# Start-up phase of the hybrid attention block: new load order and priorities, and the first two modulation groups reduced on the tensor engine

A Trainium2 kernel in Tile, reviewed for correctness before it was run.

## The reference

~~~python
import jax, jax.numpy as jnp
from jax import lax
import numpy as np
D_MODEL = 1024
BATCH = 1
SEQ = 1024
DEPTH = 1
HEAD_DIM = 64
A_Q_HEADS = 8
A_KV_HEADS = 2
A_GROUP = A_Q_HEADS // A_KV_HEADS
A_WINDOW = 128
B_HEADS = 8
B_BRANCHES = ((128, 1), (512, 4), (2048, 16))
ROT_DIM = HEAD_DIM // 4
ROPE_THETA = 500000.0
D_FF = 4 * D_MODEL
A_Q_W = A_Q_HEADS * HEAD_DIM
A_KV_W = A_KV_HEADS * HEAD_DIM
B_W = B_HEADS * HEAD_DIM
MIX_W = A_Q_W + B_W
IN_W = A_Q_W + 2 * A_KV_W + 3 * B_W
N_MOD = 6
BLOCK = 128
EPS = 1e-6
NEG_INF = -1e30
kernel_name = 'hybrid_swa_sink_dilated_sqrelu_block'
def rms_norm(x, g):
    xf = x.astype(jnp.float32)
    y = xf * lax.rsqrt(jnp.mean(xf * xf, axis=-1, keepdims=True) + EPS)
    return (y * g.astype(jnp.float32)).astype(x.dtype)
def partial_rope(x, cos, sin):
    half = ROT_DIM // 2
    x1 = x[..., :half].astype(jnp.float32)
    x2 = x[..., half:ROT_DIM].astype(jnp.float32)
    rot = jnp.concatenate([x1 * cos - x2 * sin, x2 * cos + x1 * sin], axis=-1).astype(x.dtype)
    return jnp.concatenate([rot, x[..., ROT_DIM:]], axis=-1)
def banded_attention(q, k, v, max_dist, sink=None, return_lse=False):
    n, seq_len, hk, g, dh = q.shape
    blk = min(BLOCK, seq_len)
    nb = -(-seq_len // blk)
    lp = nb * blk
    pad = lp - seq_len
    if pad:
        q = jnp.pad(q, ((0, 0), (0, pad), (0, 0), (0, 0), (0, 0)))
        k = jnp.pad(k, ((0, 0), (0, pad), (0, 0), (0, 0)))
        v = jnp.pad(v, ((0, 0), (0, pad), (0, 0), (0, 0)))
    qb = q.reshape(n, nb, blk, hk, g, dh)
    kb = k.reshape(n, nb, blk, hk, dh)
    vb = v.reshape(n, nb, blk, hk, dh)
    kcat = jnp.concatenate([jnp.pad(kb, ((0, 0), (1, 0), (0, 0), (0, 0), (0, 0)))[:, :nb], kb], axis=2)
    vcat = jnp.concatenate([jnp.pad(vb, ((0, 0), (1, 0), (0, 0), (0, 0), (0, 0)))[:, :nb], vb], axis=2)
    s = jnp.einsum('ncqhgd,nckhd->nhgcqk', qb, kcat,
                   preferred_element_type=jnp.float32) * (1.0 / float(np.sqrt(dh)))
    blocks = jnp.arange(nb)[:, None, None]
    qpos = blocks * blk + jnp.arange(blk)[None, :, None]
    kpos = (blocks - 1) * blk + jnp.arange(2 * blk)[None, None, :]
    dist = qpos - kpos
    valid = (dist >= 0) & (dist <= max_dist) & (kpos >= 0)
    s = jnp.where(valid, s, NEG_INF)
    m = jnp.max(s, axis=-1, keepdims=True)
    if sink is not None:
        sk = sink.astype(jnp.float32).reshape(hk, g)[None, :, :, None, None, None]
        m = jnp.maximum(m, sk)
        p = jnp.exp(s - m)
        denom = jnp.sum(p, axis=-1, keepdims=True) + jnp.exp(sk - m)
    else:
        p = jnp.exp(s - m)
        denom = jnp.sum(p, axis=-1, keepdims=True)
    o = jnp.einsum('nhgcqk,nckhd->ncqhgd', p / denom, vcat.astype(jnp.float32))
    o = o.reshape(n, lp, hk, g, dh)[:, :seq_len]
    if return_lse:
        lse = (m + jnp.log(denom))[..., 0]
        lse = lse.transpose(0, 3, 4, 1, 2).reshape(n, lp, hk, g)[:, :seq_len]
        return o, lse
    return o
def dilated_mixture_attention(q, k, v):
    b, s, h, dh = q.shape
    outs, lses = [], []
    for window, d in B_BRANCHES:
        sub = s // d
        def to_sub(t):
            return t.reshape(b, sub, d, h, dh).transpose(0, 2, 1, 3, 4).reshape(b * d, sub, h, dh)
        o, lse = banded_attention(to_sub(q)[:, :, :, None, :], to_sub(k), to_sub(v),
                                  window // d, return_lse=True)
        outs.append(o[:, :, :, 0].reshape(b, d, sub, h, dh).transpose(0, 2, 1, 3, 4).reshape(b, s, h, dh))
        lses.append(lse[..., 0].reshape(b, d, sub, h).transpose(0, 2, 1, 3).reshape(b, s, h))
    w = jax.nn.softmax(jnp.stack(lses, axis=0), axis=0)
    return jnp.sum(w[..., None] * jnp.stack(outs, axis=0), axis=0)
def setup_inputs(seed: int = 0) -> dict:
    key = jax.random.key(seed)
    ks = jax.random.split(key, 17)
    f32 = jnp.float32
    def gain(k, n):
        return 1.0 + 0.05 * jax.random.normal(k, (DEPTH, n), f32)
    x = jax.random.normal(ks[0], (BATCH, SEQ, D_MODEL), f32)
    c = jax.random.normal(ks[1], (BATCH, D_MODEL), f32)
    offsets = jax.random.randint(ks[2], (BATCH, 1), 0, 1024, dtype=jnp.int32)
    positions = offsets + jnp.arange(SEQ, dtype=jnp.int32)[None, :]
    w_ada = jax.random.normal(ks[3], (DEPTH, D_MODEL, N_MOD * D_MODEL), f32) * D_MODEL ** -0.5
    b_ada = 0.02 * jax.random.normal(ks[4], (DEPTH, N_MOD * D_MODEL), f32)
    g_attn_pre = gain(ks[5], D_MODEL)
    g_attn_post = gain(ks[6], D_MODEL)
    w_in = jax.random.normal(ks[7], (DEPTH, D_MODEL, IN_W), f32) * D_MODEL ** -0.5
    sink_a = jax.random.normal(ks[8], (DEPTH, A_Q_HEADS), f32)
    g_mix_a = gain(ks[9], A_Q_W)
    g_mix_b = gain(ks[10], B_W)
    w_out = jax.random.normal(ks[11], (DEPTH, MIX_W, D_MODEL), f32) * MIX_W ** -0.5
    g_mlp_pre = gain(ks[12], D_MODEL)
    g_mlp_post = gain(ks[13], D_MODEL)
    w_up = jax.random.normal(ks[14], (DEPTH, D_MODEL, D_FF), f32) * D_MODEL ** -0.5
    w_down = jax.random.normal(ks[15], (DEPTH, D_FF, D_MODEL), f32) * D_FF ** -0.5
    return {'x': x, 'c': c, 'positions': positions, 'w_ada': w_ada, 'b_ada': b_ada,
            'g_attn_pre': g_attn_pre, 'g_attn_post': g_attn_post, 'w_in': w_in,
            'sink_a': sink_a, 'g_mix_a': g_mix_a, 'g_mix_b': g_mix_b, 'w_out': w_out,
            'g_mlp_pre': g_mlp_pre, 'g_mlp_post': g_mlp_post, 'w_up': w_up, 'w_down': w_down}
def reference(x, c, positions, w_ada, b_ada, g_attn_pre, g_attn_post, w_in, sink_a,
              g_mix_a, g_mix_b, w_out, g_mlp_pre, g_mlp_post, w_up, w_down):
    b, s, _ = x.shape
    inv_freq = ROPE_THETA ** (-jnp.arange(0, ROT_DIM, 2, dtype=jnp.float32) / ROT_DIM)
    ang = positions.astype(jnp.float32)[..., None] * inv_freq
    cos = jnp.cos(ang)[:, :, None, :]
    sin = jnp.sin(ang)[:, :, None, :]
    cond = jax.nn.silu(c)
    o1 = A_Q_W
    o2 = o1 + A_KV_W
    o3 = o2 + A_KV_W
    o4 = o3 + B_W
    o5 = o4 + B_W
    for l in range(DEPTH):
        mod = (cond @ w_ada[l] + b_ada[l]).astype(x.dtype)
        sh_a, sc_a, gt_a, sh_m, sc_m, gt_m = [m[:, None, :] for m in jnp.split(mod, N_MOD, axis=-1)]
        h = rms_norm(x, g_attn_pre[l]) * (1 + sc_a) + sh_a
        proj = h @ w_in[l]
        qa = partial_rope(proj[..., :o1].reshape(b, s, A_Q_HEADS, HEAD_DIM), cos, sin)
        ka = partial_rope(proj[..., o1:o2].reshape(b, s, A_KV_HEADS, HEAD_DIM), cos, sin)
        va = proj[..., o2:o3].reshape(b, s, A_KV_HEADS, HEAD_DIM)
        qb = partial_rope(proj[..., o3:o4].reshape(b, s, B_HEADS, HEAD_DIM), cos, sin)
        kb = partial_rope(proj[..., o4:o5].reshape(b, s, B_HEADS, HEAD_DIM), cos, sin)
        vb = proj[..., o5:].reshape(b, s, B_HEADS, HEAD_DIM)
        oa = banded_attention(qa.reshape(b, s, A_KV_HEADS, A_GROUP, HEAD_DIM), ka, va,
                              A_WINDOW - 1, sink=sink_a[l])
        oa = oa.reshape(b, s, A_Q_W).astype(x.dtype)
        ob = dilated_mixture_attention(qb, kb, vb).reshape(b, s, B_W).astype(x.dtype)
        mixed = jnp.concatenate([rms_norm(oa, g_mix_a[l]), rms_norm(ob, g_mix_b[l])], axis=-1)
        y = mixed @ w_out[l]
        x = x + gt_a * rms_norm(y, g_attn_post[l])
        h = rms_norm(x, g_mlp_pre[l]) * (1 + sc_m) + sh_m
        y = jnp.square(jax.nn.relu(h @ w_up[l])) @ w_down[l]
        x = x + gt_m * rms_norm(y, g_mlp_post[l])
    return x
_drawn_inputs = setup_inputs
def setup_inputs(seed=0):
    import zlib
    import numpy as np
    out = dict(_drawn_inputs(seed))
    spreads = {}
    factors = {'sink_a': 8.0, 'g_mix_a': 2.867, 'g_mix_b': 3.076}
    for name, (base, spread) in spreads.items():
        noise = np.random.default_rng([zlib.crc32(name.encode()), seed]).standard_normal(out[name].shape)
        drawn = base * np.exp(spread * noise) if base else spread * noise
        out[name] = __import__('jax').numpy.asarray(drawn.astype(out[name].dtype))
    for name, factor in factors.items():
        out[name] = (out[name] * factor).astype(out[name].dtype)
    return out
~~~

## The kernel before

This version passed the check below.

Parts that the change does not touch are left out, as marked.

~~~python
from contextlib import ExitStack
from functools import partial
import numpy as np
import concourse.bass as bass
import concourse.tile as tile
from concourse import mybir
from concourse._compat import with_exitstack
F32 = mybir.dt.float32
F32R = mybir.dt.float32r
I32 = mybir.dt.int32
BF16 = mybir.dt.bfloat16
AF = mybir.ActivationFunctionType
ALU = mybir.AluOpType
PSUM = bass.MemoryType.PSUM
DRAM = bass.MemoryType.DRAM
P = 128
D = 1024
S = 1024
KC = D // P
TB = S // P
FF = 4096
EPS = 1e-6
BIG = 1e30
INV_FREQ = [1.0, 0.1939227432012558, 0.03760603070259094, 0.007292664609849453,
# ... lines 25 to 34 left out
TWO_PI = 2.0 * np.pi
COARSE = _split_const(np.longdouble(TWO_PI) * 4096 + np.longdouble(2.4492935982947064e-16) * 4096, 15, 7, 8)
FINE = _split_const(np.longdouble(TWO_PI) + np.longdouble(2.4492935982947064e-16), 3, 12, 4)
ROUND = float(3 << 22)
_INS = ["x", "positions", "w_ada", "b_ada", "g_attn_post", "w_in", "w_out", "g_mlp_post", "w_up", "w_down"]
CW_ID = 0
CW_C = CW_ID + P
CW_SINK = CW_C + KC
CW_COL = CW_SINK + 8
CW_F = CW_COL + 56
CW_SCL = CW_F + 8
HEAD = CW_SCL + 2
CW_MB = HEAD
CW_MA = CW_MB + 1024
CW = CW_MA + 256
PARTS_B = (((0, 64, 2, "q", 0, 2), (1, 64, 2, "k", 0, 2)), ((0, 64, 2, "q", 1, 2), (1, 64, 2, "k", 1, 2)), ())
PARTS_A = (((0, 64, 2, "q", 0, 4), (1, 64, 2, "k", 0, 1)), ((0, 128, 1, "q", 1, 2),), ((0, 64, 1, "q", 2, 4),))
FIRST_B = [*range(0, 8), *range(16, 24), *range(8, 16), *range(24, 32)]
ROWS_B = [FIRST_B[r // 2] if r % 2 == 0 else 32 + r // 2 for r in range(64)]
ROWS_A = [r // 4 if r % 4 == 0 else 16 + 3 * (r // 4) + r % 4 - 1 for r in range(64)]
# ... lines 55 to 108 left out
SURE = dict(s=0.0, t=0.0, pv=0.0, post=0.0, fin=1.0)
BONUS = dict(POOL=1.5)
PW = 0.0
# ... lines 112 to 123 left out
class Sched:
    def __init__(self):
# ... lines 126 to 131 left out
        self.filler = None
    def step(self, dur, emit, deps=(), takes=(), gives=(), prio=5, after=None, kind="", n=1):
        o = Step()
        o.n = n
# ... lines 136 to 139 left out
        return o
    def op(self, eng, dur, emit, deps=(), **kw):
        o = self.step(dur, emit, deps, **kw)
        o.alts = None
# ... lines 144 to 149 left out
        return o.ev
    def pe_op(self, stream, dur, emit, deps=(), **kw):
        o = self.step(dur, emit, deps, **kw)
        o.alts = None
# ... lines 154 to 210 left out
    def run(self, prefer):
        while True:
# ... lines 213 to 241 left out
            if e == "PE":
                if self.filler:
                    self.filler(s, o)
                    s = max(s, self.clk["PE"])
                self.pe[name].pop(0)
            elif o.alts:
# ... lines 248 to 252 left out
def t_ps(n):
    return 0.055 + 0.00083 * n
def t_sb(n):
    return 0.098 + 0.00083 * n
def t_as(n):
    return 0.2 + 0.00083 * n
def t_dv(n):
    return 0.066 + 0.00104 * n
def t_d2(n):
    return 0.066 + 0.00052 * n
def t_ptt(n):
# ... lines 264 to 266 left out
AP_COST = 0.093
AP_DV = 0.066
@with_exitstack
def hybrid_block(ctx: ExitStack, tc: tile.TileContext, x, positions, w_ada, b_ada, g_attn_post, w_in, w_out,
# ... lines 271 to 273 left out
    V, A, G, T = nc.vector, nc.scalar, nc.gpsimd, nc.tensor
    x, out = x[0], out[0]
    w_ada, w_out, w_up, w_down = w_ada[0], w_out[0], w_up[0], w_down[0]
    sc = Sched()
    op, pe_op = sc.op, sc.pe_op
    def pool(name, bufs=1, side="left", space=None, stack=ctx):
        kw = dict(name=name, bufs=bufs, reuse_waits="tile")
# ... lines 281 to 284 left out
        return stack.enter_context(tc.tile_pool(**kw))
    const = ctx.enter_context(tc.tile_pool(name="const", bufs=1))
    small = ctx.enter_context(tc.tile_pool(name="small", bufs=6))
    dram = ctx.enter_context(tc.tile_pool(name="dram", bufs=1, space=DRAM))
    def ring_l(name, dtype=F32R):
        return ph2.left.tile([P, 1024], dtype, name=name, tag="left")
    def ring_r(name):
        return ph2.right.tile([P, 1024], F32, name=name, tag="right")
    def by_k(t):
        return t[:].rearrange("p (k n) -> p k n", k=KC)
    WR, WS, NP, NV, NK, NQ, NT, NO = 6, 2, 4, 3, 2, 2, 2, 2
    r_pj, r_x, r_t, r_s, r_o, r_d = Res(2), Res(1), Res(2), Res(2), Res(1), Res(0)
    r_stg, r_w, r_wst, r_hl = Res(5), Res(WR), Res(WS), Res(0)
    r_u, r_raw, r_h2, r_wo = Res(0), Res(0), Res(0), Res(0)
    r_vt = Res(1)
    r_v, r_k, r_q, r_p, r_ph, r_ot, r_tmp = Res(NV), Res(0), Res(0), Res(NP), Res(NT), Res(NO), Res(1)
    head = const.tile([P, HEAD], F32, name="head")
# ... lines 302 to 307 left out
    ones = const.tile([P, P], F32, name="ones")
    nhalf = const.tile([P, KC], F32, name="nhalf")
    cond = const.tile([P, KC], F32, name="cond")
    bb = const.tile([P, KC, 2], F32, name="bb")
    b1m = const.tile([P, KC], F32, name="b1m")
    g_a = const.tile([P, KC], F32, name="g_a")
    s_a = const.tile([P, KC], F32, name="s_a")
    g_m = const.tile([P, KC], F32, name="g_m")
    s_m = const.tile([P, KC], F32, name="s_m")
    cosw = const.tile([P, TB, 8], F32, name="cosw")
    sinw = const.tile([P, TB, 2, 8], F32, name="sinw")
    nsink = const.tile([P, 8], F32, name="nsink")
    ssq = const.tile([P, TB], F32, name="ssq")
    rstd = const.tile([P, TB], F32, name="rstd")
    gate_d = [dram.tile([P, D], F32, name=f"gate_d{i}") for i in range(2)]
    ada_view = w_ada.rearrange("(p j) n -> p j n", j=KC)
    s_dram = [[dram.tile([P, 1024], F32, name=f"s_dram{i}_{j}") for j in range(4)] for i in range(7)]
    o_dram = [dram.tile([KC, P, 256], F32, name=f"o_dram{i}") for i in range(4)]
    x2_dram = [dram.tile([P, D], F32, name=f"x2_dram{i}") for i in range(TB)]
    left1, right0, rightv, right1 = ExitStack(), ExitStack(), ExitStack(), ExitStack()
    pool("pad_l", 1).tile([P, 24], F32, name="pad_l")
    pool("pad_r", 1, "right").tile([P, 24], F32, name="pad_r")
    hw = pool("hw", 1).tile([P, KC, 2, 1024], F32R, name="hw")
# ... lines 331 to 334 left out
    tabs = [prp.tile([P, S], F32, name=f"tab{i}") for i in range(2)]
    p0 = pool("p0", 1, "right", stack=right0)
    pj = pool("pj", 2, space=PSUM)
    px = pool("px", 1, space=PSUM)
    po = pool("po", 1, space=PSUM)
    pt = pool("pt", 2, space=PSUM)
# ... lines 341 to 347 left out
    def stage(name):
        if st.stgp is None:
            return ring_r(name)
        return st.stgp.tile([P, 1024], F32, name=name, tag="stg")
    def load(emit, nbytes, deps=(), takes=(), prio=5, gives=(), after=None, n=1):
        return op("SP", nbytes / (345e3 if prio > -500 else 370e3), emit, deps, takes=takes, prio=prio, gives=gives, after=after, n=n)
    def rsqrt_mean(dst, src, dep):
        box = []
        def first():
            box.append(small.tile([P, 8], F32, name="rs_t", tag="rs_t"))
            G.tensor_scalar(box[0][:, 0:1], src, EPS, None, ALU.add)
        e = op("POOL", 0.27, first, [dep], prio=0)
        return op("POOL", 0.55, lambda: G.tensor_tensor(dst, box[0][:, 0:1], nhalf[:, 0:1], ALU.pow), [e], prio=0)
    FIRST = 8
    AHEAD = 6
    posi = p0.tile([P, TB], I32, name="posi")
    posf = p0.tile([P, TB], F32, name="posf")
    xnT = p0.tile([P, KC, S], F32, name="xnT")
    NWA = 6
    order0 = [("x", 0), ("x", 1), ("x", 2), (0, 0), (0, 1), ("x", 3), (0, 2), ("w", 0), (0, 3), ("w", 1)]
    order0 += [("x", t) for t in range(4, TB)]
    for g in range(1, 4):
        order0 += [(g, 0), (g, 1), (g, 2), (g, 3)] + [("w", 2), ("w", 3), ("w", 4), ("w", 5)][(0, 0, 1, 3)[g]:(0, 1, 3, 4)[g]]
    beside = {a for n, a in enumerate(a for a in order0 if a[0] != "w") if n % 3 == 0}
    def r_in(a):
        return r_stg if a in beside else r_wa
    GW = 2 * P
    r_wa, r_acc = Res(NWA), Res(2)
    n_load = [0]
    def pri():
# ... lines 378 to 386 left out
    e_c = load(lambda: nc.sync.dma_start(head[:], consts[:, 0:HEAD]), 106496, prio=pri())
    wa_t, wa_e = {}, {}
    def place0(name):
        return p0.tile([P, 1024], F32, name=name, tag="wa", bufs=NWA)
    def load_ada(g, j):
        def emit():
            wa_t[g, j] = stage("wa") if (g, j) in beside else place0("wa")
            for n in range(2):
                nc.sync.dma_start(
                    wa_t[g, j][:, 512 * n:512 * n + 512].rearrange("p (i n) -> p i n", i=2),
                    ada_view[:, 2 * j + n, 0:2 * D].rearrange("p (i n) -> p i n", i=2)[:, :, g * GW:g * GW + GW])
        wa_e[g, j] = in_turn(emit, 524288, r_in((g, j)))
    x_t, x_e = {}, {}
    def load_x(tb):
        r = r_in(("x", tb))
        def emit():
            x_t[tb] = stage("x_sb") if r is r_stg else place0("x_sb")
            nc.sync.dma_start(x_t[tb][:], x[tb * P:(tb + 1) * P])
        x_e[tb] = in_turn(emit, 524288, r)
    w_raw, w_rawe, w_hl, w_e = {}, {}, {}, {}
    def load_w(u, i, prio=None, deps=()):
        def emit():
            t = w_raw[u, i] = prp.tile([P, 512], F32, name="w_st", tag="w_st", bufs=WS)
            nc.sync.dma_start(t[:], w_in[6 * u + i])
        if prio is None:
            w_rawe[u, i] = in_turn(emit, 262144, r_wst)
        else:
            w_rawe[u, i] = load(emit, 262144, deps, takes=[(r_wst, 1)], prio=prio)
    def split_w(*a):
        def hi():
            w = w_hl[a] = wpool.tile([P, 2, 512], F32R, name="w_hl", tag="w_hl")
            A.copy(w[:, 0], w_raw[a][:])
        def lo(eng):
            def f():
                w = w_hl[a]
                eng.tensor_tensor(w[:, 1], w_raw[a][:], w[:, 0].bitcast(F32), ALU.subtract)
            return f
        e = op("ACT", t_sb(512), hi, [w_rawe[a]], takes=[(r_w, 1)], prio=3)
        if a[0] == 0:
            w_e[a] = op("DVE", t_dv(512), lo(V), [e], gives=[(r_wst, 1)], prio=3)
        else:
            w_e[a] = op(("DVE", "POOL"), (t_dv(512), t_ptt(512)), (lo(V), lo(G)), [e], gives=[(r_wst, 1)], prio=3)
    e_posi = load(lambda: nc.sync.dma_start(posi[:], positions), 4096, prio=-999.5)
    for a, n in order0:
        if a == "x":
            load_x(n)
# ... lines 433 to 436 left out
    ones_r = p0.tile([P, 512], F32R, name="ones_r")
    fill = Tok()
    fill.open = False
    def f_init():
        V.memset(ones[:], 1.0)
        V.tensor_copy(ones_r[:].rearrange("p (a b) -> p a b", b=P), ones[:].unsqueeze(1).to_broadcast([P, 4, P]))
        V.memset(nhalf[:], -0.5)
    e_init = op("DVE", 0.4, f_init, prio=0)
    e = op("ACT", 0.1, lambda: A.activation(cond[:], c_raw, AF.Exp, scale=-1.0), [e_c], prio=0)
    def f_cond():
        V.tensor_scalar(cond[:], cond[:], 1.0, None, ALU.add)
        V.reciprocal(cond[:], cond[:])
        V.tensor_tensor(cond[:], cond[:], c_raw, ALU.mult)
    e_cond = op("DVE", 0.52, f_cond, [e], prio=0)
    warm = p0.tile([P, KC], F32, name="warm")
    e_sinset = op("ACT", 1.5, lambda: A.activation(warm[:], nhalf[:], AF.Sin), [e, e_init], prio=0)
    def f_cols():
        V.tensor_copy(bb[:, :, 0], cols[:, 24:32])
# ... lines 455 to 459 left out
    ang = p0.tile([P, TB, 8], F32, name="ang")
    kq = p0.tile([P, TB, 8], F32, name="kq")
    def f_turns():
        V.tensor_tensor(ang[:], posf[:].unsqueeze(2).to_broadcast([P, TB, 8]),
                        inv_f.unsqueeze(1).to_broadcast([P, TB, 8]), ALU.mult)
        for inv, parts in ((1.0 / (TWO_PI * 4096), COARSE), (1.0 / TWO_PI, FINE)):
            V.tensor_scalar(kq[:], ang[:], inv, ROUND, ALU.mult, ALU.add)
            V.tensor_scalar(kq[:], kq[:], -ROUND, None, ALU.add)
            for part in parts:
                V.scalar_tensor_tensor(ang[:], kq[:], -part, ang[:], ALU.mult, ALU.add)
        V.tensor_scalar(ang[:], ang[:], 3.1415925, -3.1415925, ALU.min, ALU.max)
        V.tensor_scalar(kq[:], ang[:], -1.0, None, ALU.mult)
        V.tensor_tensor(kq[:], kq[:], ang[:], ALU.max)
        V.tensor_scalar(kq[:], kq[:], -1.0, float(np.pi / 2), ALU.mult, ALU.add)
    e = op("DVE", 4.2, f_turns, [e_pos, e_c], prio=1)
    def f_sin():
        A.activation(sinw[:, :, 1], ang[:], AF.Sin)
        A.activation(cosw[:], kq[:], AF.Sin)
    e_xn, e_rs = [[], []], []
    e_sin = op("ACT", 0.5, f_sin, [e, e_sinset], prio=1)
    e_rope = op("DVE", 0.15, lambda: V.tensor_scalar(sinw[:, :, 0], sinw[:, :, 1], -1.0, None, ALU.mult), [e_sin],
                prio=1)
    def x_block(tb):
        def f_sq():
            junk = p0.tile([P, D], BF16, name="junk", tag="junk", bufs=1)
            A.activation(junk[:], x_t[tb][:], AF.Square, scale=1.0 / 32, accum_out=ssq[:, tb:tb + 1])
        e = op("ACT", t_sb(D) + AP_COST, f_sq, [x_e[tb]], prio=2)
        e = rsqrt_mean(rstd[:, tb:tb + 1], ssq[:, tb:tb + 1], e)
        e_rs.append(e)
        e = op(("ACT", "DVE"), (t_sb(D) + AP_COST, t_d2(D) + AP_DV),
               (lambda: A.mul(x_t[tb][:], x_t[tb][:], rstd[:, tb:tb + 1]),
                lambda: V.tensor_scalar(x_t[tb][:], x_t[tb][:], rstd[:, tb:tb + 1], None, ALU.mult)), [e], prio=2)
        box = {}
        r_x_ = r_in(("x", tb))
        for g in range(2):
            def tr(g=g):
                box[g] = pt.tile([P, 4, P], F32, name="pxt", tag="t")
                for k in range(4):
                    T.transpose(box[g][:, k], x_t[tb][:, (4 * g + k) * P:(4 * g + k + 1) * P], ident)
            d = pe_op("xt", 0.43, tr, [e], takes=[(r_t, 1)], gives=[(r_x_, 1)] if g else [])
            def ev(fn, g=g):
                return lambda: fn(xnT[:, 4 * g:4 * g + 4, tb * P:(tb + 1) * P], box[g][:])
            e_xn[tb // 4].append(op(("ACT", "DVE"), (t_ps(512), t_dv(512)), (ev(A.copy), ev(V.tensor_copy)), [d],
                                    gives=[(r_t, 1)], prio=2))
    e_hh, e_hl = {}, {}
    def mod_group(g):
        b = {}
        e = e_cond
        c = slice(2 * g, 2 * g + 2)
        for j in range(4):
            def f(j=j):
                for n in range(2):
                    w, cj = wa_t[g, j][:, 512 * n:512 * n + 512], cond[:, 2 * j + n:2 * j + n + 1]
                    if j == n == 0:
                        b["acc"] = p0.tile([P, 512], F32, name="acc_a", tag="acc_a", bufs=2)
                        V.tensor_scalar(b["acc"][:], w, cj, None, ALU.mult)
                    else:
                        V.scalar_tensor_tensor(b["acc"][:], w, cj, b["acc"][:], ALU.mult, ALU.add)
            e = op("DVE", 1.25 if j == 0 else 1.54, f, [wa_e[g, j], e],
                   takes=[(r_acc, 1)] if j == 0 else [], gives=[(r_in((g, j)), 1)], prio=1)
        def pm():
            b["ps"] = px.tile([P, 2, 2], F32, name="pm", tag="x")
            for k in range(2):
                for i in range(2):
                    T.matmul(b["ps"][:, k, i:i + 1], b["acc"][:, GW * i + k * P:GW * i + k * P + P], ones[:, 0:1],
                             start=True, stop=True)
        ep = pe_op("mod", 0.9, pm, [e, e_init], takes=[(r_x, 1)], gives=[(r_acc, 1)])
        def gs():
            ps = b["ps"]
            V.tensor_tensor(g_a[:, c], ps[:, :, 1], bb[:, c, 1], ALU.add)
            V.tensor_tensor(g_a[:, c], g_a[:, c], cols[:, 8 + 2 * g:10 + 2 * g], ALU.mult)
            V.tensor_tensor(s_a[:, c], ps[:, :, 0], bb[:, c, 0], ALU.add)
        eg = op("DVE", 0.26, gs, [ep, e_cols], gives=[(r_x, 1)], prio=0)
        for half in ((0, 1) if g == 0 else (None,)):
            for k in range(2 * g, 2 * g + 2):
# ... lines 535 to 538 left out
    def mod_chunk(k, eg, half):
# ... lines 540 to 542 left out
        hh, hl = (hw[:, t0 // 4 * 4 + k // 2:t1 - 3 + k // 2:4, i, k % 2 * 512:k % 2 * 512 + 512] for i in range(2))
        deps = [eg] + (e_xn[0] + e_xn[1] if half is None else e_xn[half])
        def full(eng):
            if eng is A:
                return lambda: A.activation(h, h, AF.Identity, bias=s_a[:, k:k + 1], scale=g_a[:, k:k + 1])
            return lambda: V.tensor_scalar(h, h, g_a[:, k:k + 1], s_a[:, k:k + 1], ALU.mult, ALU.add)
        eh = op("ACT", t_sb(n) + 2 * AP_COST, lambda: A.activation(hh, h, AF.Identity, bias=s_a[:, k:k + 1],
                                                                  scale=g_a[:, k:k + 1]), deps, prio=0)
        e = op("ACT", t_sb(n) + 2 * AP_COST, full(A), [eh], prio=0)
        e = op("DVE", t_dv(n), lambda: V.tensor_tensor(hl, h, hh.bitcast(F32), ALU.subtract), [e],
               prio=0)
        for x in (0, 1) if half is None else (half,):
            e_hh[k, x], e_hl[k, x] = eh, e
    for tb in range(TB):
        x_block(tb)
    for g in range(4):
        mod_group(g)
    def tables(groups, place, r_place, r_bank, bank, deps):
        for i in range(2):
# ... lines 562 to 572 left out
            for x in range(2):
                def f_t(x=x, b=b):
                    b[x] = bank()
                    for j in range(4):
                        T.transpose(b[x][:, j], b["t"][:, 4 * x + j], ident)
                d = pe_op("tab", 0.43, f_t, [e, e_hh[3, 1]], takes=[(r_bank, 1)], gives=[(r_place, 1)] if x and r_place else [])
                e_tab[x].append(op("ACT", t_ps(512) + AP_COST, lambda i=i, x=x, b=b: A.mul(
                    tabs[i][:, 512 * x:512 * x + 512], b[x][:].rearrange("p b t -> p (b t)"), scl[0]), [d] + deps[x],
                                   gives=[(r_bank, 1)], prio=2))
    e_tab = [[], []]
    tables([(0, 2, 4), (1, 8, 1)], lambda i: vring.tile([P, TB, P], F32, name="rows", tag="v"), r_v, r_t,
           lambda: pt.tile([P, 4, P], F32, name="ptab", tag="t"), [[], []])
    op("ACT", 1.6, lambda: A.activation(warm[:], nhalf[:], AF.Exp), [e_sin] + [e_hl[KC - 1, x] for x in range(2)],
       prio=8)
    qs, ks, vs, e_q, e_k, n_in = {}, {}, {}, {}, {}, {}
    acc_at = [(pj, "pj", r_pj)] * 2 + [(po, "o", r_o)] + [(psp, "s", r_s)] * 2 + [(pt, "t", r_t)]
    def evac(u, x, c, get_ps, done, r_bank):
        isb = u > 1
# ... lines 591 to 602 left out
        if c == 0:
# ... lines 604 to 611 left out
            e0 = e_rot[u, x] = op("DVE", 4 * t_dv(512), f_rope, [done] + e_tab[x], takes=[(r_stg, 1)],
                                  gives=[(r_bank, 1)], prio=2)
            eh = op("ACT", t_sb(512), lambda: A.copy(b["t"][:, 0], b["f"][:, 1]), [e0], prio=2)
            def f_lo(eng):
                return lambda: eng.tensor_tensor(b["t"][:, 1], b["f"][:, 1], b["f"][:, 0], ALU.subtract)
            el = op(("DVE", "POOL"), (t_dv(512), t_ptt(512)), (f_lo(V), f_lo(G)), [eh], prio=2)
        elif parts:
            n = P if c < 2 else parts[-1][1]
# ... lines 620 to 623 left out
            def f_lo():
                V.scalar_tensor_tensor(b["t"][:n, 1], get_ps()[:n], -0.125 if sc_ is None else sc_[:n],
                                       b["f"][:n, 0], ALU.mult, ALU.subtract)
            eh = op("ACT", t_ps(512) + AP_COST, f_hi, [done, e_rot[u, x]], takes=[(r_stg, 1)], prio=2)
            el = op("DVE", t_dv(512) + AP_DV, f_lo, [eh], gives=[(r_bank, 1)] if c < 2 else [], prio=2)
        if parts:
            for whose in ("k", "q") if c == 0 else ("q", "k"):
# ... lines 631 to 635 left out
                for s_ in ((0, 1) if not both else (None,)):
                    new = c == 0 and whose == "k" and s_ in (0, None)
                    def f_st(s_=s_, new=new, mine=mine, whose=whose, nh=nh, both=both):
                        if new:
                            if not x:
                                ks[u] = kring.tile([P, 2, 1024], F32R, name="kt", tag="kt")
                            qs[u, x] = qring.tile([P, 4, 512], F32R, name="qt", tag="qt")
# ... lines 643 to 657 left out
                    by = sum(a[1] * 2048 * (4 if both else 1) for a in mine)
                    e = load(f_st, by, [eh if s_ == 0 else el] + ([] if new else [e_new[u, x]]),
                             takes=[(r_k, 1 - x), (r_q, 1)] if new else [], prio=-12, n=len(mine) * (2 if both else 1),
                             gives=[(r_stg, 1)] if last else [], after=after)
# ... lines 662 to 666 left out
        def f_vt():
            b["vt"] = prp.tile([P, 512], F32, name="vt", tag="vt", bufs=1)
            A.copy(b["vt"][:64 * nh], get_ps()[o:])
        e = op("ACT", t_ps(512), f_vt, [done] + ([el] if parts else []), takes=[(r_vt, 1)], gives=[(r_bank, 1)], prio=2)
        def f_pv():
            b["pv"] = px.tile([P, 4, 64 * nh], F32, name="pv", tag="x")
            for j in range(4):
                T.transpose(b["pv"][:, j], b["vt"][:64 * nh, j * P:(j + 1) * P], ident[:64 * nh, :64 * nh])
        e = pe_op("post", 0.43, f_pv, [e], takes=[(r_x, 1), (r_v, 1)], gives=[(r_vt, 1)])
        def part(s_):
            return vs[u, x][:, :, :nh, s_], b["pv"][:].rearrange("p j (h d) -> p j h d", h=nh)
        def f_vh():
            vs[u, x] = vring.tile([P, 4, 2, 2, 64], F32R, name="v_hl", tag="v")
            A.copy(*part(0))
        def f_vl():
            V.tensor_tensor(part(1)[0], part(1)[1], part(0)[0].bitcast(F32), ALU.subtract)
        e = op("ACT", t_ps(256 * nh), f_vh, [e], prio=2)
        op("DVE", t_dv(256 * nh), f_vl, [e], gives=[(r_x, 1)], prio=2, after=posted)
    e_rot, e_new = {}, {}
    def dense(dur, emit, deps, **kw):
        return pe_op("dense", dur, emit, deps, **kw)
    def w_at(u, c, k):
        return divmod(3 * k + c, 4) if u == 0 else (2 * c + k // 4, k % 4)
    def proj_mm(ps, u, c, k, x, part):
        i, n = w_at(u, c, k)
        w, n = w_hl[u, i], slice(n * P, n * P + P)
        h = [hw[:, 4 * x + k // 2, i, k % 2 * 512:k % 2 * 512 + 512] for i in range(2)]
        ps = ps[:]
        if part != 1:
            T.matmul(ps, w[:, 0, n], h[0], start=(k == 0), stop=False)
            T.matmul(ps, w[:, 1, n], h[0], start=False, stop=False)
        if part != 0:
            T.matmul(ps, w[:, 0, n], h[1], start=False, stop=(k == KC - 1))
    def tick():
        st.d += 1 / (6 * KC)
    FILL, accs = 3, {}
    def filler(start, o):
        if fill.open or e_init.t is None:
            return
        idle = start - max(sc.clk["PE"], e_init.t + 0.2)
        n = int(max(0.75 * idle, 0.5 * min(o.dur, 2.0)) / 0.22)
        for _ in range(n):
            T.matmul(accs[FILL][:], ones_r[:, :P], ones_r[:], start=True, stop=True)
        sc.clk["PE"] += max(0.0, 0.22 * n - max(0.0, idle))
    sc.filler = filler
    def first_unit():
        order = [(k, part, x, c) for x in range(2) for k in range(2) for part in range(2) for c in range(3)]
        order += [(k, part, x, c) for k in range(2, AHEAD) for part in range(2) for x in range(2) for c in range(3)]
        order += [(k, part, x, c) for x in range(2) for c in range(3) for k in range(AHEAD, KC) for part in range(2)]
        last = {w_at(0, c, k)[0]: i for i, (k, _, _, c) in enumerate(order)}
        accs[FILL] = acc_at[FILL][0].tile([P, 512], F32, name="acc", tag=acc_at[FILL][1])
        acc_at[FILL][2].free.pop()
        for i, (k, part, x, c) in enumerate(order):
            a = 3 * x + c
            pl, tag, r = acc_at[a]
            first = k == 0 and part == 0 and a != FILL
            def emit(k=k, part=part, x=x, c=c, a=a, pl=pl, tag=tag, first=first):
                if first:
                    accs[a] = pl.tile([P, 512], F32, name="acc", tag=tag)
                fill.open |= a == FILL
                proj_mm(accs[a], 0, c, k, x, part)
            def after(k=k, part=part):
                if part:
                    tick()
                if k == KC - 1:
                    sc.filler = None
            d = dense(0.454 if part == 0 else 0.227, emit,
                      [w_e[0, w_at(0, c, k)[0]], (e_hl if part else e_hh)[k, x]] + (e_xn[0] + e_xn[1] if a == 5 else []),
                      takes=[(r, 1)] if first else [], after=after, gives=[(r_w, 1)] if last[w_at(0, c, k)[0]] == i else [])
            if k == KC - 1 and part:
                yield (0, x, c, lambda a=a: accs[a], d, r)
    for a in first_unit():
        evac(*a)
    def proj_tile(u, x, c):
        b = []
        for k in range(KC):
            def emit(k=k):
                if k == 0:
                    b.append(pj.tile([P, 512], F32, name="pj", tag="pj"))
# ... lines 746 to 749 left out
            if u == 5 and c == 2 and k % 2:
                gives.append((r_wo, 1))
            d = dense(0.681, emit, [w_e[u, w_at(u, c, k)[0]]], takes=[(r_pj, 1)] if k == 0 else [], gives=gives, after=tick)
        evac(u, x, c, lambda: b[0], d, r_pj)
    def next_unit_w(u, deps=()):
# ... lines 755 to 760 left out
    def feed_proj():
        if len(sc.pe.get("dense", [])) <= 4 and todo_dense:
# ... lines 763 to 765 left out
            if (u, x, c) == (2, 0, 0):
                for e_ in e_tab:
                    e_.clear()
                tables([(0, 1, 4)], lambda i: stage("rows")[:].rearrange("p (b r) -> p b r", b=TB), r_stg, r_x,
                       lambda: px.tile([P, 4, P], F32, name="ptab", tag="x"), [[e_rot[1, 0]], [e_rot[1, 1]]])
            proj_tile(u, x, c)
        return not todo_dense
    def open_attention():
        if any(x.t is None for x in e_tab[0] + e_tab[1] + list(e_hl.values())):
            return False
        nonlocal kring, qring, pprob, pth, opool, adp, mask_a, mask_b, e_mask
# ... lines 777 to 787 left out
        masks = mkp.tile([P, 1280], F32, name="masks")
# ... lines 789 to 792 left out
        sc.launch.append(feed_ada)
        return True
    kring = qring = pprob = pth = opool = adp = mask_a = mask_b = e_mask = None
    sc.launch += [feed_proj, open_attention]
    NADA = 24
# ... lines 798 to 800 left out
    r_adacc = Res(1)
    def ada_piece(i, eng, accp, psum, r_ps, r_acc=None):
        g, jp = divmod(i, 4)
        col = 2 * D + g * 512
# ... lines 805 to 809 left out
        def f_acc():
# ... lines 811 to 813 left out
            for j in range(2):
                cj = cond[:, 2 * jp + j:2 * jp + j + 1]
                if jp == 0 and j == 0:
                    eng.tensor_scalar(ada.acc[:, :512], wa[:, 0], cj, 1.0, ALU.mult, ALU.mult)
# ... lines 818 to 822 left out
        e = op("DVE" if eng is V else "POOL", 1.2 if eng is V else 3.64, f_acc,
               [el, ada.e], takes=[(r_acc or r_adacc, 1)] if jp == 0 else [], gives=[(r_stg, 1)], prio=9)
        ada.e = e
        if jp < 3:
# ... lines 827 to 830 left out
        def f_fin():
            b.append(psum())
            if row:
                T.matmul(b[0][:, :512], ones[:], ada.acc[:, :512], start=True, stop=True)
            else:
                for k in range(4):
                    T.matmul(b[0][:, k:k + 1], ada.acc[:, k * P:(k + 1) * P], ones[:, 0:1], start=True, stop=True)
        ef = pe_op("fin", 0.86 if row else 0.45, f_fin, [e], takes=[(r_ps, 1)],
                   gives=[(r_acc or r_adacc, 1)])
        if row:
            gate, gp = (gate_d[0], g_attn_post) if g < 2 else (gate_d[1], g_mlp_post)
# ... lines 842 to 868 left out
    def feed_ada():
        if st.d > 1.0 + ada.i * 4.1 / NADA and ada.i < NADA:
            ada_piece(ada.i, G, lambda: adp.tile([P, 512], F32, name="ada_acc", tag="ada_acc", bufs=1), lambda: px.tile([P, 512], F32, name="ada_ps", tag="x"), r_x)
# ... lines 872 to 878 left out
    UB = 2 * (2 * (0.108 + 0.117 + 0.173 + 4 * 0.227 + 0.108 + 0.117 + 0.173 + 0.227) + 0.107 * 36 + 0.43 * 10)
    UA = 0.86 * 8 + 0.43 * 15 + 0.43 * 15
    def need(it):
        return 2 * it[0] + (it[1] // 2 if it[0] > 1 else it[1] // 4) + 1
    def count(it):
        return it[1] + 1 if it[0] > 1 else (2 if it[1] else 1)
    def progress(dur, it):
        st.a += dur / (UB if it[0] > 1 else UA)
    def emit_item(i):
# ... lines 888 to 894 left out
    def s_b(i, it, rec):
# ... lines 896 to 899 left out
        for qi in range(2):
            qb = 2 * tp + qi
            W = (qb + 1) * P
            last_mn = None
            b = {}
            for c0 in range(0, W, 512):
# ... lines 906 to 908 left out
                def f_s(c0=c0, cw=cw, m=m, qi=qi, qb=qb, W=W, b=b):
                    if m == 0:
                        if qi == 0 or not shared:
                            rec.tile = pprob.tile([P, 4 * 257], F32, name="p_sb", tag="p")
                        off = 2 * tp * P + P if shared and qi else 0
                        rec.p.append(rec.tile[:, off:off + W])
                        b["mn"] = small.tile([P, 2], F32, name="mn", tag="mn")
                    s = b["s", m] = psp.tile([P, 512], F32, name="s_ps", tag="s")
# ... lines 917 to 931 left out
                e = pe_op("s", d, f_s, deps, takes=[(r_s, 1), (r_p, slot)], gives=gives, after=after)
                def f_max(c0=c0, cw=cw, m=m, qi=qi, W=W, b=b):
                    mn = b["mn"]
                    V.tensor_tensor_reduce(rec.p[qi][:, c0:c0 + cw], b["s", m][:, :cw],
# ... lines 936 to 938 left out
            def f_exp(m=m, qi=qi, b=b):
                b["den"] = small.tile([P, 1], F32, name="den", tag="den")
# ... lines 941 to 947 left out
    def s_a_(i, it, rec):
# ... lines 949 to 955 left out
        def f_sink():
            rec.p = pprob.tile([P, 4 * 257], F32, name="p_sb", tag="p")[:].rearrange("p (h k) -> p h k", h=4)
            G.tensor_copy(rec.p[:, :, 256], nsink[:, 4 * kv:4 * kv + 4])
            b["mn"] = small.tile([P, 4], F32, name="mn4", tag="mn4")
            b["den"] = small.tile([P, 4], F32, name="den4", tag="den4")
        es = op("POOL", 0.15, f_sink, [e_cols], takes=[(r_p, 1)], prio=2)
        for j in range(2):
            def f_s(j=j):
                s = b["s", j] = psp.tile([P, 2, 256], F32, name="s_ps", tag="s")
# ... lines 965 to 987 left out
        e = op("DVE", 0.17, lambda: V.reciprocal(b["den"][:], b["den"][:]), ea, prio=0)
        def part(h, eng):
            def f():
                p, d = rec.p[:, h, k0:256], b["den"][:, h:h + 1]
# ... lines 992 to 999 left out
    def t_pv(i, it, rec, ch, nch):
# ... lines 1001 to 1005 left out
        def f_t():
            p = b["pt"] = pt.tile([P, 512], F32, name="pt_ps", tag="t")
# ... lines 1008 to 1021 left out
        def f_hi():
            b["ph"] = pth.tile([P, 2, 512], F32R, name="ph", tag="ph")
# ... lines 1024 to 1028 left out
        def f_pv():
            if ch == 0:
                rec.o = (px if i % 2 else po).tile([P, 512], F32, name="o_ps", tag="x" if i % 2 else "o")
# ... lines 1032 to 1063 left out
        if isb:
            u, tp, h = it
            def f_o1():
                ob["tmp"] = opool.tile([64, 512], F32, name="otmp", tag="otmp", bufs=1)
                A.copy(ob["tmp"][:, :256], rec.o[64:128, :256])
            def f_o2():
                ob["ot"] = opool.tile([64, 512], F32, name="ot", tag="ot")[:, :256]
# ... lines 1071 to 1075 left out
        else:
            u, qb = it
            kv = u
            def f_o1():
                ob["tmp"] = opool.tile([64, 512], F32, name="otmp", tag="otmp", bufs=1)
                A.copy(ob["tmp"][:], rec.o[64:128])
            e0 = op("ACT", t_ps(512), f_o1, [ep], takes=[(r_tmp, 1)], prio=0)
            def f_o2():
                ob["ot"] = opool.tile([64, 512], F32, name="ot", tag="ot")
# ... lines 1085 to 1102 left out
    wo_dram = [[dram.tile([P, 1024], F32, name=f"wo_dram{k}_{i}") for i in range(2)] for k in range(4, KC)]
# ... lines 1104 to 1125 left out
    WO_AT = (2.2, 3.0, 3.8, 4.6)
# ... lines 1127 to 1151 left out
    def open_out():
# ... lines 1153 to 1162 left out
        ph2.junk = pool("junk2", 1).tile([P, D], BF16, name="junk2")
# ... lines 1164 to 1192 left out
    def out_block(tb):
# ... lines 1194 to 1218 left out
        def f_pm():
            b["pm"] = px.tile([P, 2], F32, name="pm_o", tag="x")
            for i in range(2):
                T.matmul(b["pm"][:, i:i + 1], b["sq"][:, i, 0], ones[:, 0:1], start=True, stop=True)
            b["rab"] = small.tile([P, 2], F32, name="rab", tag="rab")
        e = pe_op("misc", 0.25, f_pm, [e], takes=[(r_x, 1)], gives=[(r_u if late else ph2.r_o, 1)])
        box = []
        def f_r1():
            t = small.tile([P, 8], F32, name="rs_t", tag="rs_t")
# ... lines 1228 to 1237 left out
        for n, m, k in order:
            c0 = n * 512
            bank, tag, r_b = (psp, "s", r_s) if m else (pj, "pj", r_pj)
            def f_mm(k=k, n=n, m=m, c0=c0, bank=bank, tag=tag):
                if k == 4 * m:
                    b["ps", n, m] = bank.tile([P, 512], F32, name="y_ps", tag=tag)
# ... lines 1244 to 1256 left out
            if m == 0:
                def f_ya(c0=c0, n=n):
                    if n == 0:
                        b["y"] = ring_l("y_sb", F32)
# ... lines 1261 to 1263 left out
            else:
                def f_yb(c0=c0, n=n):
                    y = b["y"][:, c0:c0 + 512]
                    V.scalar_tensor_tensor(y, b["ps", n, 1][:], b["rab"][:, 1:2], y, ALU.mult, ALU.add)
                ey.append(op("DVE", t_dv(512) + AP_DV, f_yb, [e, ea[n]], gives=[(r_b, 1)], prio=0))
        def f_sq(col, first):
            def f():
                if first:
                    b["st"] = small.tile([P, 4], F32, name="st2", tag="st2")
                A.activation(ph2.junk[:], b["y"][:], AF.Square, accum_out=b["st"][:, col:col + 1])
            return f
        def norm(col, dep):
            bx = []
            def f1():
                t = small.tile([P, 8], F32, name="rs_t", tag="rs_t")
# ... lines 1279 to 1306 left out
        for kg in range(2):
            def f_t(kg=kg):
                b["px", kg] = pt.tile([P, 4, P], F32, name="px2", tag="t")
# ... lines 1310 to 1344 left out
    NW = 4
    ORDER = ("P1", "P2", "P6", "P5", "P7", "P3", "P4")
    FIRST_UP = ("P1", "P2", "P5", "P6", "P7", "P3", "P4")
    LAST = ("P1", "P2", "P6", "P5", "P3", "P7", "P4")
    CHAIN = ("P1", "P6", "P7", "P4")
    OPERANDS = dict(P1=("11", "11"), P2=("12", "21"), P6=("S2", "T2"), P5=("S1", "T1"), P7=("S3", "T3"),
                    P3=("S4", "22"), P4=("22", "T4"))
    GOES_TO = dict(P1="11", P2="11", P6="12", P5="22", P7="22", P3="12", P4="21")
    BANKS = ([(pj, "pj", r_pj)] * 2 + [(psp, "s", r_s)] * 2,
# ... lines 1354 to 1400 left out
    def split(prio, rec, side, src, deps, free, pieces=None):
# ... lines 1402 to 1404 left out
        for i, c in enumerate(pieces or (slice(0, 512),)):
            for j in range(2):
                def hi(i=i, j=j, c=c):
# ... lines 1408 to 1412 left out
                    else:
                        A.copy(out[j][0], flat(src[j]))
                def lo(j=j, c=c):
                    if pieces:
                        V.tensor_tensor(halves_of(out[j][1])[:, :, c], pair(src[j])[:, :, c],
# ... lines 1418 to 1514 left out
    PIECES = (slice(0, 3 * P), slice(3 * P, 4 * P))
# ... lines 1516 to 1591 left out
    def product(h, p):
# ... lines 1593 to 1615 left out
        for m, k in order:
            bank, tag, r_b = banks[m]
            def f_mm(m=m, k=k, bank=bank, tag=tag):
                if starts and k == 0:
                    ps[m] = bank.tile([P, 512], F32, name="mlp_ps", tag=tag)
# ... lines 1621 to 1682 left out
    def finish(tb, n, e):
# ... lines 1684 to 1686 left out
        def f_sq():
            if first:
                s.t = small.tile([P, 4], F32, name="st3", tag="st3", bufs=TB)
# ... lines 1690 to 1722 left out
    RAW = ("11", "21", "12", "22")
# ... lines 1724 to 1740 left out
    def feed_ada2():
        if ada.i < 32:
            if ada.i >= NADA and ml.begun > 8 + 2 * (ada.i - NADA):
                ada_piece(ada.i, V, lambda: stage("ada_acc"),
                          lambda: px.tile([P, 512], F32, name="ada_ps", tag="x"), r_x, r_stg)
# ... lines 1746 to 1753 left out
    LEAD = 0.8
# ... lines 1755 to 1761 left out
def kernel(**inputs):
# ... lines 1763 to 1768 left out
    for name, a in _host({n: np.asarray(a) for n, a in inputs.items()}).items():
        arrays[f"in_{name}"] = a
        args.append(nc.dram_tensor(f"in_{name}", a.shape, _mybir.dt.from_np(a.dtype), kind="ExternalInput").ap())
    o = nc.dram_tensor("out_x", (1, S, D), F32, kind="ExternalOutput").ap()
# ... lines 1773 to 1777 left out
~~~

## The change

The change shortens the start of the kernel, where x is normalised and transposed and the attention scale and shift are computed from w_ada. For groups 0 and 1 the DVE multiply-accumulate chain is replaced by matmuls that contract each w_ada tile directly with the matching column of cond and accumulate over eight row slices in one PSUM tile. Loads are reordered to suit, DVE and ACT priorities are retuned, the full-precision modulated h may run on either engine, and the first projection unit runs seven k chunks ahead. The warm-up filler is limited to idle time ahead of the projection matmuls.

~~~diff
--- before.py
+++ after.py
@@ -358,17 +358,14 @@
             G.tensor_scalar(box[0][:, 0:1], src, EPS, None, ALU.add)
         e = op("POOL", 0.27, first, [dep], prio=0)
         return op("POOL", 0.55, lambda: G.tensor_tensor(dst, box[0][:, 0:1], nhalf[:, 0:1], ALU.pow), [e], prio=0)
     FIRST = 8
-    AHEAD = 6
+    AHEAD = 7
     posi = p0.tile([P, TB], I32, name="posi")
     posf = p0.tile([P, TB], F32, name="posf")
     xnT = p0.tile([P, KC, S], F32, name="xnT")
     NWA = 6
-    order0 = [("x", 0), ("x", 1), ("x", 2), (0, 0), (0, 1), ("x", 3), (0, 2), ("w", 0), (0, 3), ("w", 1)]
-    order0 += [("x", t) for t in range(4, TB)]
-    for g in range(1, 4):
-        order0 += [(g, 0), (g, 1), (g, 2), (g, 3)] + [("w", 2), ("w", 3), ("w", 4), ("w", 5)][(0, 0, 1, 3)[g]:(0, 1, 3, 4)[g]]
+    order0 = [('x', 0), (0, 0), ('x', 1), (0, 1), ('x', 2), ('x', 3), (0, 2), ('x', 4), ('w', 0), (0, 3), ('x', 5), (1, 0), ('x', 6), ('x', 7), (1, 1), ('w', 1), (2, 0), (2, 1), (1, 2), ('w', 2), (1, 3), (2, 2), (2, 3), ('w', 3), (3, 0), (3, 1), (3, 2), ('w', 4), ('w', 5), (3, 3)]
     beside = {a for n, a in enumerate(a for a in order0 if a[0] != "w") if n % 3 == 0}
     def r_in(a):
         return r_stg if a in beside else r_wa
     GW = 2 * P
@@ -422,9 +419,9 @@
                 eng.tensor_tensor(w[:, 1], w_raw[a][:], w[:, 0].bitcast(F32), ALU.subtract)
             return f
         e = op("ACT", t_sb(512), hi, [w_rawe[a]], takes=[(r_w, 1)], prio=3)
         if a[0] == 0:
-            w_e[a] = op("DVE", t_dv(512), lo(V), [e], gives=[(r_wst, 1)], prio=3)
+            w_e[a] = op("DVE", t_dv(512), lo(V), [e], gives=[(r_wst, 1)], prio=1)
         else:
             w_e[a] = op(("DVE", "POOL"), (t_dv(512), t_ptt(512)), (lo(V), lo(G)), [e], gives=[(r_wst, 1)], prio=3)
     e_posi = load(lambda: nc.sync.dma_start(posi[:], positions), 4096, prio=-999.5)
     for a, n in order0:
@@ -482,14 +479,14 @@
     def x_block(tb):
         def f_sq():
             junk = p0.tile([P, D], BF16, name="junk", tag="junk", bufs=1)
             A.activation(junk[:], x_t[tb][:], AF.Square, scale=1.0 / 32, accum_out=ssq[:, tb:tb + 1])
-        e = op("ACT", t_sb(D) + AP_COST, f_sq, [x_e[tb]], prio=2)
+        e = op("ACT", t_sb(D) + AP_COST, f_sq, [x_e[tb]], prio=3)
         e = rsqrt_mean(rstd[:, tb:tb + 1], ssq[:, tb:tb + 1], e)
         e_rs.append(e)
         e = op(("ACT", "DVE"), (t_sb(D) + AP_COST, t_d2(D) + AP_DV),
                (lambda: A.mul(x_t[tb][:], x_t[tb][:], rstd[:, tb:tb + 1]),
-                lambda: V.tensor_scalar(x_t[tb][:], x_t[tb][:], rstd[:, tb:tb + 1], None, ALU.mult)), [e], prio=2)
+                lambda: V.tensor_scalar(x_t[tb][:], x_t[tb][:], rstd[:, tb:tb + 1], None, ALU.mult)), [e], prio=3)
         box = {}
         r_x_ = r_in(("x", tb))
         for g in range(2):
             def tr(g=g):
@@ -499,15 +496,30 @@
             d = pe_op("xt", 0.43, tr, [e], takes=[(r_t, 1)], gives=[(r_x_, 1)] if g else [])
             def ev(fn, g=g):
                 return lambda: fn(xnT[:, 4 * g:4 * g + 4, tb * P:(tb + 1) * P], box[g][:])
             e_xn[tb // 4].append(op(("ACT", "DVE"), (t_ps(512), t_dv(512)), (ev(A.copy), ev(V.tensor_copy)), [d],
-                                    gives=[(r_t, 1)], prio=2))
+                                    gives=[(r_t, 1)], prio=0))
+    ON_PE = (0, 1)
     e_hh, e_hl = {}, {}
     def mod_group(g):
         b = {}
         e = e_cond
         c = slice(2 * g, 2 * g + 2)
-        for j in range(4):
+        if g in ON_PE:
+            for j in range(4):
+                def f_p(j=j):
+                    if j == 0:
+                        b["ps"] = px.tile([P, 2, 2], F32, name="pm", tag="x")
+                    for n in range(2):
+                        for k in range(2):
+                            for i in range(2):
+                                c0 = 512 * n + GW * i + k * P
+                                T.matmul(b["ps"][:, k, i:i + 1], wa_t[g, j][:, c0:c0 + P],
+                                         cond[:, 2 * j + n:2 * j + n + 1], start=(j == n == 0), stop=(j == 3 and n == 1),
+                                         skip_group_check=True)
+                ep = pe_op("mod", 0.92, f_p, [wa_e[g, j], e], takes=[(r_x, 1)] if j == 0 else [],
+                           gives=[(r_in((g, j)), 1)])
+        for j in range(4 if g not in ON_PE else 0):
             def f(j=j):
                 for n in range(2):
                     w, cj = wa_t[g, j][:, 512 * n:512 * n + 512], cond[:, 2 * j + n:2 * j + n + 1]
                     if j == n == 0:
@@ -515,16 +527,17 @@
                         V.tensor_scalar(b["acc"][:], w, cj, None, ALU.mult)
                     else:
                         V.scalar_tensor_tensor(b["acc"][:], w, cj, b["acc"][:], ALU.mult, ALU.add)
             e = op("DVE", 1.25 if j == 0 else 1.54, f, [wa_e[g, j], e],
-                   takes=[(r_acc, 1)] if j == 0 else [], gives=[(r_in((g, j)), 1)], prio=1)
+                   takes=[(r_acc, 1)] if j == 0 else [], gives=[(r_in((g, j)), 1)], prio=4)
         def pm():
             b["ps"] = px.tile([P, 2, 2], F32, name="pm", tag="x")
             for k in range(2):
                 for i in range(2):
                     T.matmul(b["ps"][:, k, i:i + 1], b["acc"][:, GW * i + k * P:GW * i + k * P + P], ones[:, 0:1],
                              start=True, stop=True)
-        ep = pe_op("mod", 0.9, pm, [e, e_init], takes=[(r_x, 1)], gives=[(r_acc, 1)])
+        if g not in ON_PE:
+            ep = pe_op("mod", 0.9, pm, [e, e_init], takes=[(r_x, 1)], gives=[(r_acc, 1)])
         def gs():
             ps = b["ps"]
             V.tensor_tensor(g_a[:, c], ps[:, :, 1], bb[:, c, 1], ALU.add)
             V.tensor_tensor(g_a[:, c], g_a[:, c], cols[:, 8 + 2 * g:10 + 2 * g], ALU.mult)
@@ -546,12 +559,12 @@
             if eng is A:
                 return lambda: A.activation(h, h, AF.Identity, bias=s_a[:, k:k + 1], scale=g_a[:, k:k + 1])
             return lambda: V.tensor_scalar(h, h, g_a[:, k:k + 1], s_a[:, k:k + 1], ALU.mult, ALU.add)
         eh = op("ACT", t_sb(n) + 2 * AP_COST, lambda: A.activation(hh, h, AF.Identity, bias=s_a[:, k:k + 1],
-                                                                  scale=g_a[:, k:k + 1]), deps, prio=0)
-        e = op("ACT", t_sb(n) + 2 * AP_COST, full(A), [eh], prio=0)
+                                                                  scale=g_a[:, k:k + 1]), deps, prio=1)
+        e = op(("ACT", "DVE"), (t_sb(n) + 2 * AP_COST, t_d2(n) + 2 * AP_DV), (full(A), full(V)), [eh], prio=2)
         e = op("DVE", t_dv(n), lambda: V.tensor_tensor(hl, h, hh.bitcast(F32), ALU.subtract), [e],
-               prio=0)
+               prio=1)
         for x in (0, 1) if half is None else (half,):
             e_hh[k, x], e_hl[k, x] = eh, e
     for tb in range(TB):
         x_block(tb)
@@ -703,9 +716,9 @@
     def filler(start, o):
         if fill.open or e_init.t is None:
             return
         idle = start - max(sc.clk["PE"], e_init.t + 0.2)
-        n = int(max(0.75 * idle, 0.5 * min(o.dur, 2.0)) / 0.22)
+        n = int(max(0.75 * idle, 0.0 if o.kind == "wide" else 0.5 * min(o.dur, 2.0)) / 0.22)
         for _ in range(n):
             T.matmul(accs[FILL][:], ones_r[:, :P], ones_r[:], start=True, stop=True)
         sc.clk["PE"] += max(0.0, 0.22 * n - max(0.0, idle))
     sc.filler = filler
@@ -729,10 +742,10 @@
                 if part:
                     tick()
                 if k == KC - 1:
                     sc.filler = None
-            d = dense(0.454 if part == 0 else 0.227, emit,
-                      [w_e[0, w_at(0, c, k)[0]], (e_hl if part else e_hh)[k, x]] + (e_xn[0] + e_xn[1] if a == 5 else []),
+            d = dense(0.454 if part == 0 else 0.227, emit, kind="wide",
+                      deps=[w_e[0, w_at(0, c, k)[0]], (e_hl if part else e_hh)[k, x]] + (e_xn[0] + e_xn[1] if a == 5 else []),
                       takes=[(r, 1)] if first else [], after=after, gives=[(r_w, 1)] if last[w_at(0, c, k)[0]] == i else [])
             if k == KC - 1 and part:
                 yield (0, x, c, lambda a=a: accs[a], d, r)
     for a in first_unit():
~~~

## The check

The check is the build for the chip, then a run in the instruction-level simulator with its race detector on. The run must end, and the outputs must be finite and agree with the reference within bounds. The ways it can end:

A. it passes
B. a data race: two accesses to the same memory (SBUF, PSUM or DRAM) that nothing orders, a PSUM bank conflict among them
C. a semaphore race: a wait that different increments can meet, or an increment or clear that is not ordered with a wait and can change what the wait sees
D. deadlock or hang: instructions wait on each other for ever, whether the build finds the cycle, the simulator stops, or the run times out
E. NaN or inf turns up in an output or on the way
F. wrong values: finite, but they differ from the reference by more than the check allows
G. a read of memory that was never written or still holds another tile's data, or an access out of bounds
H. the build refuses the kernel: no space, an operand or instruction that the hardware rules do not allow, or a check of the builder such as low-precision accumulation
I. the chip stops the program with an error

## The review, before the run

**PSUM accumulation in `f_p` (least trusted).** One tile `px.tile([P, 2, 2], F32, name="pm", tag="x")` holds four accumulators, columns (k, i), all in one bank and on the same 128 partitions. Each should sum eight matmuls, j = 0..3 by n = 0..1. The flag is `start=(j == n == 0)`, which does not depend on k or i, so the first four matmuls all start.

The Trainium skill's "PSUM — Partial Sum Buffer" page says a starting matmul clears the written bits of the whole 2 KiB bank on the quadrants it writes. It clears the bits and leaves the data alone. A later non-starting matmul adds where the bit is set and overwrites where it is clear.

Trace for j = 0, n = 0:
- (0,0) starts: the bits are {(0,0)}.
- (0,1) starts: the bits are {(0,1)}.
- (1,0) starts: the bits are {(1,0)}.
- (1,1) starts: the bits are {(1,1)}.

At n = 1, (0,0), (0,1) and (1,0) find their bits clear and overwrite the n = 0 partial sum. Only (1,1) adds. From j = 1 on, all four bits are set and accumulation is right.

Three of the four columns therefore lose slice 2j+n = 0, which is 128 of the 1024 rows of w_ada. `skip_group_check=True` turns off the check that could object to interleaved groups and leaves the bits as they are. The removed path was safe because each column in `pm` was one matmul with `start=True, stop=True`.

**Size of the error.** `gs` uses i = 0 as shift and i = 1 as scale. Groups 0 and 1 thus get wrong shifts in chunks 0–3 and wrong scales in chunks 0 and 2. With w_ada at std 1/32 and E[silu(c)²] near 0.36, the lost part has variance about 128 × 0.36 / 1024 = 0.045, or std about 0.2. The whole modulation has std about 0.6. This feeds every projection, is finite, and is far above the error of a kernel that splits operands into high and low parts.

**Indices.** Column `512*n + GW*i + k*P` matches the load layout (n, i, 256 columns), and `cond[:, 2*j+n]` matches `ada_view[:, 2*j+n]`. Safe.

**Ordering of the bank.** `r_x` is taken at j = 0 and returned by `gs`, which depends on the last `ep`. The "mod" stream is in order, so group 1 waits for group 0. Filler, transposes and dense matmuls that run between them use other banks. `f_p` reads cond under `e_cond` and does not use `ones`.

**Load slots.** Each of the 24 x and ada tiles appears once in `order0`, and w 0–5 appear once each. The first six r_wa users are (0,0), x1, x2, x3, x4 and (0,3). All are freed without needing a later load. Group 2 tiles loaded before (1,2) drain through DVE with `r_acc` of 2. For their slots, `w` loads wait only on splits. No cycle found.

**In-place h.** `full(V)` or `full(A)` follows `eh`, and `hl` follows it. Rounding differs slightly between engines, but hl is taken from the h actually stored. Safe.

**AHEAD = 7.** Every (k, part, x, c) still occurs once, k = 0 starts, and k = 7 part 1 stops and yields. `last` is recomputed from the order. Safe.

**Filler.** It writes bank FILL only until `fill.open`, and the k = 0 matmul then starts that bank afresh. `kind="wide"` goes through `step`, which already has that argument. Its handling is in omitted lines, so a small doubt remains there.

**Doubt about the main finding.** It falls only if the simulator clears bits per written element rather than per bank.

Chances: A 9%, B 1%, C 1%, D 3%, E 1%, F 80%, G 1%, H 3%, I 1%.

Forecast: F

## The result

The version gave wrong values.

~~~text
output 0 (1, 1024, 1024): relative error 1.468e-01 (under 2e-2 is asked for); farthest at (0, 483, 359): 2.8341712951660156 for 0.9564720392227173
~~~

## Why

**The fault.** The new `f_p` keeps four sums in one tile, `px.tile([P, 2, 2], F32, name="pm", tag="x")`. All four lie in one PSUM bank, on the same 128 partitions, at columns (k, i). Each should add eight products, one for each value of 2j+n. The start flag is `start=(j == n == 0)`, which tests j and n but neither k nor i. At j = 0, n = 0 it is therefore true for four matmuls in a row.

The Trainium skill's page "PSUM — Partial Sum Buffer" says a starting matmul clears the written bits of its whole bank on the quadrants it covers, and leaves the data alone. A later matmul without the flag adds where the bit is set and overwrites where it is clear.

Bits that are set, in issue order:
- After (0,0), (0,1), (1,0) and (1,1) at n = 0, only (1,1) is set, because each start wiped its predecessors.
- At j = 0, n = 1, columns (0,0), (0,1) and (1,0) overwrite their first partial sum and set their bits. Column (1,1) adds.
- From j = 1 on, all four columns add.

Three columns end with seven of their eight slices. With `"(p j) n -> p j n"`, the lost slice is the 128 rows of w_ada whose index is a multiple of 8. The last matmuls carry `stop`, and nothing reports the loss.

**How it reaches the output.** `gs` reads i = 0 into `s_a` and i = 1 into `g_a`. For g in `ON_PE = (0, 1)`, the shifts of chunks 0 to 3 and the scales of chunks 0 and 2 are wrong. The missing term has a standard deviation of about 0.2, against about 0.6 for the whole modulation. Both feed h for every token, then `proj_mm`, attention and the MLP. A finite relative error of 1.468e-01 is of a plausible size for this. That figure and the farthest point, (0, 483, 359), were not derived, since w_in and attention mix the chunks.

**Repair (not run).** No repair is shown. The smallest one is `start=(j == n == k == i == 0)`. The first matmul of the group then clears the written bits of the whole bank. The other three first matmuls find their bits clear and overwrite whatever the bank held, and later ones add. The columns are disjoint, so this is the first idiom on that page. By that page's rules it gives each column all eight terms and does not merely silence a check.

Going by its name, `skip_group_check=True` suppresses a complaint about interleaved groups and changes no flag of a matmul; the start flags explain the loss without it. Whether the build or simulator would object without it is not shown.

The other edits are not needed to explain the error: `order0`, `AHEAD = 7`, the priorities, the DVE choice for full h, and the filler's `"wide"` rule. No run separates them from the flag, so a second, smaller error among them is not excluded. Some scheduler code they use is left out.

## On a chip

Yes: the chip would lose the same partial sums and raise no error, so only a comparison with a reference would show it. This rests on the Trainium skill's page "PSUM — Partial Sum Buffer", which reports as measured on trn2 that a second starting matmul in a bank and quadrant makes the first group's next matmul overwrite.

## The review in hindsight

The forecast was right, with the right cause. The deciding step was to read the flag against the loop variables: "The flag is `start=(j == n == 0)`, which does not depend on k or i, so the first four matmuls all start." The review then followed the written bits through those four matmuls and the next four, which showed exactly which columns lose a slice and that (1,1) survives.

Comparing with the removed path helped. There, each column was one matmul with `start=True, stop=True`, so clearing a neighbour's bits could do no harm. The estimate of about 0.2 against 0.6 turned the mechanism into a forecast of a visible failure.

The review named the one open condition of its main finding, that the simulator clears bits per bank. The failing values agree with that but do not isolate it. No real flaw is found in the argument. It stopped short of stating the one-flag repair that its own trace implies.

## What to carry to other kernels

When several accumulators share a PSUM bank and their matmuls interleave, write out the start flag for every matmul in issue order and follow the written bits of the whole bank. Once one of those sums has begun and still has matmuls to come, no other matmul in that bank and quadrant may start; a sum that begins without the flag needs columns of its own whose bits the first start cleared or, on trn2, whose data was set to zero beforehand. Look hardest where single-matmul columns become multi-step sums, because a layout that was safe with `start=True, stop=True` on each column can stop being safe. A flag that skips a group check leaves that proof to the reader.
